# A change to a kernel

A Trainium2 kernel in Tile. Each change is traced through the code before it is run; then its result is given, and at the end why.

## The inputs

From the reference program:

~~~python
D_MODEL = 1024
BATCH = 1
SEQ = 512
DEPTH = 2
CHUNK = 64
N_MIXERS = 2
N_CONV_LAYERS = (DEPTH + 1) // 2
N_SSD_LAYERS = DEPTH // 2
N_MOD = 6
EPS = 1e-6
SC_WIDTH = 3
M_EXPAND = 2
M_D_INNER = M_EXPAND * D_MODEL
M_HEAD_DIM = 64
M_N_HEADS = M_D_INNER // M_HEAD_DIM
M_N_GROUPS = 8
M_HEADS_PER_GROUP = M_N_HEADS // M_N_GROUPS
M_D_STATE = 128
M_CONV_WIDTH = 4
M_CONV_DIM = M_D_INNER + 2 * M_N_GROUPS * M_D_STATE
M_IN_DIM = M_D_INNER + M_CONV_DIM + M_N_HEADS
SSD_CHUNK = CHUNK
D_FF = -(-8 * D_MODEL // (3 * 256)) * 256
kernel_name = "hybrid_shortconv_ssd_streaming_trunk"
_drawn_inputs = setup_inputs
def setup_inputs(seed: int = 0) -> dict:
    key = jax.random.key(seed)
    ks = jax.random.split(key, 20)
    f32 = jnp.float32
    nrm = lambda k, shape, scale: jax.random.normal(k, shape, f32) * scale
    dt_init = jnp.exp(jax.random.uniform(ks[11], (N_SSD_LAYERS, M_N_HEADS), f32,
                                         np.log(1e-3), np.log(1e-1)))
    return {
        "x": nrm(ks[0], (BATCH, SEQ, D_MODEL), 1.0),
        "c": nrm(ks[1], (BATCH, D_MODEL), 1.0),
        "ada_w": nrm(ks[2], (D_MODEL, DEPTH * N_MOD * D_MODEL), 0.5 * D_MODEL ** -0.5),
        "ada_b": nrm(ks[3], (DEPTH * N_MOD * D_MODEL,), 0.02),
        "norm_g": 1.0 + nrm(ks[4], (DEPTH, 4, D_MODEL), 0.02),
        "a_w_in": nrm(ks[5], (N_CONV_LAYERS, D_MODEL, 3 * D_MODEL), D_MODEL ** -0.5),
        "a_conv_w": nrm(ks[6], (N_CONV_LAYERS, SC_WIDTH, D_MODEL), SC_WIDTH ** -0.5),
        "a_w_out": nrm(ks[7], (N_CONV_LAYERS, D_MODEL, D_MODEL), D_MODEL ** -0.5),
        "m_w_in": nrm(ks[8], (N_SSD_LAYERS, D_MODEL, M_IN_DIM), D_MODEL ** -0.5),
        "m_conv_w": nrm(ks[9], (N_SSD_LAYERS, M_CONV_WIDTH, M_CONV_DIM), M_CONV_WIDTH ** -0.5),
        "m_conv_b": nrm(ks[10], (N_SSD_LAYERS, M_CONV_DIM), 0.02),
        "m_dt_bias": dt_init + jnp.log(-jnp.expm1(-dt_init)),
        "m_a_log": jnp.log(jax.random.uniform(ks[12], (N_SSD_LAYERS, M_N_HEADS), f32, 1.0, 16.0)),
        "m_d": 1.0 + nrm(ks[13], (N_SSD_LAYERS, M_N_HEADS), 0.1),
        "m_norm_g": 1.0 + nrm(ks[14], (N_SSD_LAYERS, M_D_INNER), 0.02),
        "m_w_out": nrm(ks[15], (N_SSD_LAYERS, M_D_INNER, D_MODEL), M_D_INNER ** -0.5),
        "f_w_in": nrm(ks[16], (DEPTH, D_MODEL, 2 * D_FF), D_MODEL ** -0.5),
        "f_w_out": nrm(ks[17], (DEPTH, D_FF, D_MODEL), D_FF ** -0.5),
    }
def setup_inputs(seed=0):
    import zlib
    import numpy as np
    out = dict(_drawn_inputs(seed))
    spreads = {}
    factors = {'norm_g': 2.715, 'm_conv_b': 8.0, 'm_d': 28.264, 'm_norm_g': 42.831}
    for name, (base, spread) in spreads.items():
        noise = np.random.default_rng([zlib.crc32(name.encode()), seed]).standard_normal(out[name].shape)
        drawn = base * np.exp(spread * noise) if base else spread * noise
        out[name] = __import__('jax').numpy.asarray(drawn.astype(out[name].dtype))
    for name, factor in factors.items():
        out[name] = (out[name] * factor).astype(out[name].dtype)
    return out
~~~

## The kernel

This version passes the check below. Parts that the changes do not touch are left out, as marked.

~~~python
from contextlib import ExitStack
import concourse.bass as bass
import concourse.tile as tile
from concourse import mybir
from concourse.masks import make_identity, make_upper_triangular
from concourse._compat import with_exitstack
F32 = mybir.dt.float32
F32R = mybir.dt.float32r
AF = mybir.ActivationFunctionType
ALU = mybir.AluOpType
AX = mybir.AxisListType
PSUM = bass.MemoryType.PSUM
DRAM = bass.MemoryType.DRAM
P = 128
T = 512
# ... lines 16 to 18 left out
NF = DFF // P
# ... lines 20 to 26 left out
HALVES = (slice(0, 256), slice(256, 512))
FULL = slice(0, 512)
MUL, ADD, SUB = ALU.mult, ALU.add, ALU.subtract
# ... lines 30 to 36 left out
):
# ... lines 38 to 45 left out
    wst_p = ctx.enter_context(tc.tile_pool(name="wst", bufs=2))
# ... lines 47 to 105 left out
    def ada_fold(acc, dst):
        dve.tensor_reduce(dst, acc.rearrange("p (b r) -> p b r", r=32), axis=AX.X, op=ADD, apply_transpose=True)
    def ada_fin(col0, part, bank=aux_ps):
# ... lines 109 to 112 left out
        for b in range(4):
            r = slice(b * 32, (b + 1) * 32)
# ... lines 115 to 120 left out
        elif kind == 2:
# ... lines 122 to 127 left out
    def ada_stage(j0, n, stage):
        res = []
        for b in range(2):
            c0 = b * D + j0 * P
            parts = []
            for q in range(n):
                st = stage()
                rows = slice(q * D // n, (q + 1) * D // n)
                dma(st, ada_w[rows, c0:c0 + n * P].rearrange("(k p) f -> p k f", p=P))
                parts.append(st)
            res.append(parts)
# ... lines 139 to 165 left out
    def split_w(src, dst, nk):
        act.copy(dst[:, 0, :nk, :], src)
        dve.tensor_tensor(dst[:, 1, :nk, :], src, dst[:, 0, :nk, :].bitcast(F32), SUB)
    def load_w(srcs, nk=KD, k0=0, later=None):
# ... lines 170 to 175 left out
        for b in range(o // P):
# ... lines 177 to 180 left out
            else:
                later.append((lambda sw=sw, w=w: act.copy(w[:, 0, :nk, :], sw),
                              lambda sw=sw, w=w: dve.tensor_tensor(w[:, 1, :nk, :], sw,
                                                                   w[:, 0, :nk, :].bitcast(F32), SUB)))
            res.append(w)
        return res
    def load_wo(m, hf, k0, nk, later=None, stage=None):
        src = m[k0 * P:(k0 + nk) * P, hf * T:(hf + 1) * T].rearrange("(k p) f -> p k f", p=P)
        if stage is None:
            st = wst_p.tile([P, 4, T], F32, tag="wst", name="wsto")
            dma(st[:, :nk, :], src)
        res = []
        for k in range(0, nk, 2):
# ... lines 194 to 196 left out
            else:
                sk = stage()
                dma(sk, src[:, k:k + 2, :])
            if later is None:
                split_w(sk, w, 2)
            else:
                later.append(lambda sk=sk, w=w: split_w(sk, w, 2))
            res += [(k0 + k, w, 0), (k0 + k + 1, w, 1)]
        return res
    def load_lead(srcs, tile4, later=None):
# ... lines 207 to 215 left out
        for b in range(o // P):
            parts = [tile4([P, 2, 4, P], F32R, "whl4") for _ in range(2)]
            for i, w in enumerate(parts):
                def op(w=w, src=st[:, 4 * i:4 * i + 4, b * P:(b + 1) * P]):
                    split_w(src, w, 4)
                if later is None:
                    op()
                else:
                    later.append(op)
            res.append(parts)
# ... lines 226 to 228 left out
    def mm3(dst, w, kk, a, sl, start, stop):
        pe.matmul(dst, w_at(w, 0, kk), a[:, 0, sl], start=start, stop=False)
        pe.matmul(dst, w_at(w, 0, kk), a[:, 1, sl], start=False, stop=False)
        pe.matmul(dst, w_at(w, 1, kk), a[:, 0, sl], start=False, stop=stop)
# ... lines 233 to 263 left out
    def make_h(s, j, hj, src, sl):
# ... lines 265 to 267 left out
        def value():
            us.append(t2("u")[:, :n])
            dve.tensor_scalar(us[0], src, acol[:, s * 8 + j:s * 8 + j + 1], mods[:, q:q + 1], MUL, ADD)
        return (value, lambda: act.activation(hj[:, 0, sl], src, AF.Identity, bias=mods[:, q:q + 1],
                                       scale=acol[:, s * 8 + j:s * 8 + j + 1]),
                lambda: dve.tensor_tensor(hj[:, 1, sl], us[0], hj[:, 0, sl].bitcast(F32), SUB))
# ... lines 274 to 291 left out
""".split()
    LATE = 3
    def out_begin(s, w, get_act, K, gg, xn_tile, first, lead, after, stage=None):
        ys = [None, None]
        mk = (mm_ps, aux_ps) if first == "mm" else (aux_ps, mm_ps)
        def mm_tiles(hf, ks, tiles, get=get_act):
            for k, wt, kk in ks:
                a = get(k)
                for t in tiles:
                    tk = slice(t * P, (t + 1) * P)
# ... lines 302 to 320 left out
        class Boundary:
# ... lines 322 to 329 left out
            def cols(self, hf):
                return slice(hf * T, (hf + 1) * T)
# ... lines 332 to 349 left out
            def rt1(self, _, t):
                st = self.st[t]
                st["s1"] = small(1)
                act.activation(st["s1"], st["s2"][:, 1:2], AF.Sqrt, bias=st["b1"], scale=1.0 / D)
            def rc1(self, _, t):
                dve.reciprocal(self.st[t]["s1"], self.st[t]["s1"])
            def x(self, hf, t):
                c = self.cols(hf)
                dve.scalar_tensor_tensor(xt[t][:, c], self.yg[hf, t], self.st[t]["s1"], xt[t][:, c], MUL, ADD)
                if s == 3:
                    dma(out[0, t * P:(t + 1) * P, c], xt[t][:, c])
            def x_end(self):
                for q, put in zip(HALVES, (dma_s, dma)):
                    c = slice(T + q.start, T + q.stop)
                    dve.scalar_tensor_tensor(xt[3][:, c], self.yg[1, 3][:, q], self.st[3]["s1"], xt[3][:, c], MUL, ADD)
                    put(out[0, 3 * P:, c], xt[3][:, c])
            def xs(self, hf, t):
# ... lines 367 to 369 left out
                src, ss = xt[t][:, self.cols(hf)], st["s4"][:, hf:hf + 1]
                if (hf, t) == (1, 3):
                    dve.scalar_tensor_tensor(self.xn[t][hf], src, 1.0, src, MUL, MUL, accum_out=ss)
                else:
                    act.activation(self.xn[t][hf], src, AF.Square, accum_out=ss)
# ... lines 375 to 384 left out
            def xn_(self, hf, t):
                dst, src, r = self.xn[t][hf], xt[t][:, self.cols(hf)], self.st[t]["s3"]
                if hf == 0:
                    act.activation(dst, src, AF.Copy, scale=r)
                else:
                    dve.tensor_scalar(dst, src, r, None, MUL)
# ... lines 391 to 397 left out
            def u_(self, hi, j):
                u = self.u[hi, j] = tmp.tile([P, 256], F32, tag="uh", name="u", bufs=2)
                src = self.pt[hi, j // 2][:, j % 2 * 256:(j % 2 + 1) * 256]
                o = (s + 1) * 8 + j
                a, b = acol[:, o:o + 1], mods[:, (s + 1) * 24 + j:(s + 1) * 24 + j + 1]
                if j // 2 % 2 == 1:
                    dve.tensor_scalar(u, src, a, b, MUL, ADD)
                else:
                    act.activation(u, src, AF.Identity, bias=b, scale=a)
            def hi(self, hi, j):
                act.copy(self.h[j][:, 0, HALVES[hi]], self.u[hi, j])
            def lo(self, hi, j):
                sl = HALVES[hi]
                dve.tensor_tensor(self.h[j][:, 1, sl], self.u[hi, j], self.h[j][:, 0, sl].bitcast(F32), SUB)
# ... lines 412 to 420 left out
            def rest(self, i):
                for kk in range(2, KD):
                    mm3(self.acc[i][:, HALVES[1]], self.ws[i], kk, self.h[kk], HALVES[1], False, kk == KD - 1)
# ... lines 424 to 429 left out
        def finish(tail=None, ws=None):
# ... lines 431 to 443 left out
            return bd.h, [bd.acc[i] for i in range(6)], bd.rest, more
# ... lines 445 to 457 left out
    with ExitStack() as ph:
        ada_p.append(ph.enter_context(tc.tile_pool(name="adap", bufs=3, reuse_waits="tile")))
# ... lines 460 to 485 left out
        def lead_load(kp, step=2):
            st = lead_src[kp] = wst_p.tile([P, 2, 768], F32, tag="wst", name="wst_l")
            for k in range(0, 2, step):
                yield
                for i, c0 in enumerate((D, 2 * D, 0)):
# ... lines 491 to 498 left out
        def lead_split(kp, ks, q, part):
            w, src = lead[kp][q], lead_src[kp][:, ks, (slice(0, T), slice(T, 768))[q]]
            if part == 0:
                act.copy(w[:, 0, ks, :], src)
            else:
                dve.tensor_tensor(w[:, 1, ks, :], src, w[:, 0, ks, :].bitcast(F32), SUB)
# ... lines 505 to 533 left out
        def busy(dst, n):
            for _ in range(n):
                pe.matmul(dst, ident, ident, start=True, stop=True)
# ... lines 537 to 543 left out
        with tc.manual_schedule(engines={PE_ENGINE, mybir.EngineType.SP, mybir.EngineType.Activation,
# ... lines 545 to 566 left out
            rows_stat(0, slice(0, D), dve, ss[:, 0:1])
# ... lines 568 to 570 left out
            rows_scale(0, slice(0, D), dve)
# ... lines 572 to 574 left out
            rows_stat(1, slice(0, D), act, ss[:, 1:2])
            rows_root(1, ss[:, 1:2])
            rows_recip(1)
            rows_scale(1, slice(0, D), act)
# ... lines 579 to 582 left out
            rows_stat(2, slice(0, D), dve, ss[:, 2:3])
            rows_root(2, ss[:, 2:3])
            s2, b1 = small(2), small(1)
            rows_stat(3, slice(0, T), dve, s2[:, 0:1])
            rows_stat(3, slice(T, D), act, s2[:, 1:2])
            dve.tensor_scalar(b1, s2[:, 0:1], 1.0 / D, EPS, MUL, ADD)
            rows_recip(2)
            rows_scale(2, slice(0, D), dve)
# ... lines 591 to 598 left out
            rows_scale(3, slice(0, T), dve)
            rows_scale(3, slice(T, D), act)
            for j in range(KD - 1):
                turn(3, j)
            lead_ps = [None] * 6
            hdo = {}
            def acc_of(i):
                if lead_ps[i] is None:
                    lead_ps[i] = (aux_ps if i < 2 else mm_ps)("li")
                return lead_ps[i]
# ... lines 609 to 614 left out
            def step(name):
# ... lines 616 to 618 left out
                elif name == "q7":
                    xtr.append(aux_ps("xtr"))
# ... lines 621 to 624 left out
                elif kind == "A":
# ... lines 626 to 634 left out
                elif kind in "ETR":
                    next(mods_[int(i)])
                elif kind in "uHl":
# ... lines 638 to 640 left out
                    hdo[j]["uHl".index(kind)]()
                elif kind == "w":
# ... lines 643 to 645 left out
                    lead_split(kk // 2, slice(kk % 2, kk % 2 + 1) if kk < 2 else slice(0, 2),
                               "lb".index(name[2]), "cs".index(name[1]))
# ... lines 648 to 650 left out
                elif name[:2] == "k0" and name[2] in "abc":
                    kmm(0, int(name[3]), ("abc".index(name[2]),))
# ... lines 653 to 661 left out
            def ada_begin(n):
                quarters.extend((c0, kh) for c0 in ada_sets[:n] for kh in range(4))
                del ada_sets[:n]
# ... lines 665 to 669 left out
            def ada_load():
                if quarters:
# ... lines 672 to 674 left out
                    ada_st.append((c0, kh, st))
            def ada_steps():
                n = 0
                while ada_st:
# ... lines 679 to 683 left out
                    for k in range(2):
                        ada_madd(acc, st[:, k, :], kh * 2 + k)
                        if k:
                            ada_load()
                            if kh == 3:
                                ada_fold(acc, part[:, n % 2 * 16:n % 2 * 16 + 16])
                                if n % 2:
                                    fins.append(ada_fin(c0 - 512, part, mm_ps if len(fins) == 2 else aux_ps))
# ... lines 692 to 715 left out
            def gate_b(j, psb):
# ... lines 717 to 719 left out
                acts.append(a)
                return lambda: dve.tensor_tensor(a[:, 1, :], u, a[:, 0, :].bitcast(F32), SUB)
# ... lines 722 to 726 left out
            gate_c(0, lead_ps[0])
            split(0)
            gate_c(1, lead_ps[1])
            gate_v(0, lead_ps[2])
            split(1)
            gate_v(1, lead_ps[3])
            taps(0)
            lows = [gate_b(0, lead_ps[4])]
            taps(1)
            lows.append(gate_b(1, lead_ps[5]))
# ... lines 737 to 739 left out
            for k in range(18):
# ... lines 741 to 743 left out
                elif k == 14:
                    ops = next(parts[0])
                    splits += [(op,) for op in ops]
                tiles.append(in_chunk(ws[k], h))
                if i == 0 and k:
                    lows.append(gate_b(jp - 1, tiles[k - 1]))
                elif i in (1, 2):
                    gate_c(jp + i - 1, tiles[k - 1])
                elif i in (3, 4):
                    gate_v(jp + i - 3, tiles[k - 1])
                    taps(jp + i - 3)
                elif i == 5:
                    lows.append(gate_b(jp, tiles[k - 1]))
# ... lines 757 to 773 left out
                if k == 13:
                    ggs.append(make_gg(0, gg_tile))
# ... lines 776 to 789 left out
            tail.append(load_wo(w_out0, 1, KD - 4, 4, todo[4], ada_tile))
# ... lines 791 to 798 left out
        h, lead_ps, rest, more = begun
# ... lines 800 to 802 left out
        def gate(f, pst):
            gates[f] = t2("g")
            act.activation(gates[f], pst, AF.Silu)
        def up(f, pst):
            g, a = gates[f], act_tile(f"ff{f}")
            dve.tensor_mul(g, pst, g)
            act.copy(a[:, 0, :], g)
            acts.append(a)
            lows.append(lambda: dve.tensor_tensor(a[:, 1, :], g, a[:, 0, :].bitcast(F32), SUB))
# ... lines 812 to 820 left out
        def sums(n):
            for _ in range(n):
                have = len(fins)
                next(madds, None)
                if len(fins) > have:
                    todo.append(ada_end(have))
        with tc.manual_schedule(engines={PE_ENGINE, mybir.EngineType.SP, mybir.EngineType.Activation,
# ... lines 828 to 830 left out
            for i, f in ((0, 0), (2, 0), (1, 1), (3, 1), (4, 2), (5, 3)):
                rest(i)
                if i in (2, 3):
                    up(f, lead_ps[i])
                    sums(1)
                    low_parts()
                else:
                    gate(f, lead_ps[i])
# ... lines 839 to 842 left out
            for k in range(2 * NF - 6):
                if k % 2 == 0 and k < 2 * NF - 10:
                    load_pair(k // 2 + 1)
                elif k == 2 * NF - 10:
                    ops = next(parts[0])
                    splits += [(op,) for op in ops]
                tiles.append(in_chunk(ws[k], h))
# ... lines 850 to 852 left out
                if j < 2 and k > 2:
                    gate(4 + 2 * q + j, tiles[k - 1])
                elif k:
                    up(2 + 2 * q + j, tiles[k - 1])
# ... lines 857 to 860 left out
                if k == 2 * NF - 12:
                    ggs.append(make_gg(1, gg_tile))
            up(NF - 1, tiles[-1])
# ... lines 864 to 872 left out
        h, lead_ps, rest, wz1 = begun
        assert not ada_sets and not quarters
    with ExitStack() as ph:
# ... lines 876 to 893 left out
        def dt_steps(raw):
# ... lines 895 to 926 left out
            dve.tensor_tensor(z, pc[:, P:2 * P], cs2, SUB)
# ... lines 928 to 948 left out
        def conv4(pst, cidx, dst):
# ... lines 950 to 956 left out
            act.activation(dst, u, AF.Silu)
# ... lines 958 to 960 left out
        class Group:
# ... lines 962 to 970 left out
            def weights(self, i):
# ... lines 972 to 974 left out
                elif i == 1:
# ... lines 976 to 979 left out
            def conv(self, i, pst):
                g = self.g
                dst, c = ((self.xs[0], 2 * g), (self.xs[1], 2 * g + 1), (self.bt, 16 + g), (self.ct, 24 + g))[i]
                return conv4(pst, c, dst)
# ... lines 984 to 991 left out
            def step_a(self):
# ... lines 993 to 1017 left out
                for cc in range(NCH):
                    sl = slice(cc * P, (cc + 1) * P)
# ... lines 1020 to 1027 left out
            def states(self):
# ... lines 1029 to 1036 left out
                for cc, src in ((1, ps01[:, 1, :]), (2, ps2[:, 0, :])):
                    dve.tensor_tensor(hv(prev[:, cc, :]), hv(prev[:, cc - 1, :]),
                                      dec[:, 4 * g:4 * g + 4, cc].unsqueeze(2).to_broadcast([P, 4, HD]), MUL)
                    dve.tensor_add(prev[:, cc, :], prev[:, cc, :], src)
            def e_sub(self, q):
                e = self.e[:, 2 * q:2 * q + 2]
                for hh in range(2):
                    for cc in range(NCH):
                        sl = slice(cc * P, (cc + 1) * P)
                        hd = 4 * self.g + 2 * q + hh
                        dve.tensor_scalar(e[:, hh, sl], e[:, hh, sl], cs_tok[:, hd, cc:cc + 1], 0.0,
                                          SUB, ALU.min)
# ... lines 1049 to 1057 left out
            def step_c(self, q):
                g = self.g
                pyo = aux_ps("yo")
                for cc in range(1, NCH):
                    sl = slice(cc * P, (cc + 1) * P)
# ... lines 1063 to 1065 left out
                for cc in range(NCH):
                    sl = slice(cc * P, (cc + 1) * P)
# ... lines 1068 to 1087 left out
                ygs.append(y0)
            def split_sq(self):
# ... lines 1090 to 1092 left out
                dve.tensor_tensor(lo, self.accg, hi.bitcast(F32), SUB)
# ... lines 1094 to 1111 left out
        def y_act(k):
# ... lines 1113 to 1116 left out
            dve.tensor_tensor(a[:, 1, :], ygs[k], a[:, 0, :].bitcast(F32), SUB)
# ... lines 1118 to 1127 left out
        with tc.manual_schedule(engines={PE_ENGINE, mybir.EngineType.Activation, mybir.EngineType.DVE}):
            cur, nxt, nn = Group(0), Group(1), Group(2)
            nxt.weights(0)
            convs = [cur.conv(i, lead_ps[1 + i]) for i in range(4)]
            rest(0)
            raw = dt_raw(lead_ps[0])
            rest(1)
# ... lines 1135 to 1139 left out
            rest(2)
# ... lines 1141 to 1144 left out
            rest(3)
            next(convs[2])
            rest(4)
            next(convs[3])
            rest(5)
# ... lines 1150 to 1161 left out
            cur.project_z(0, lead_ps[5])
# ... lines 1163 to 1167 left out
            for i in range(2):
                conv2.append(nxt.project(i))
# ... lines 1170 to 1178 left out
            conv2.append(nxt.project(2))
# ... lines 1180 to 1189 left out
            conv2.append(nxt.project(3))
# ... lines 1191 to 1206 left out
            for g in range(1, NG - 1):
# ... lines 1208 to 1231 left out
                conv2.append(nxt.project(2))
# ... lines 1233 to 1237 left out
                conv2.append(nxt.project(3))
# ... lines 1239 to 1267 left out
            ops = next(parts[0])
            for op in ops[:3]:
                op()
            cur.step_a()
            for op in ops[3:]:
                op()
            next(parts[0])
            for q in range(2):
                cur.e_mul(q)
            for op in next(parts[0]):
                op()
            cur.states()
            next(parts[0])
            for op in next(parts[0]):
                op()
            ops = next(parts[1])
            for op in ops[:5]:
                op()
            cur.step_cc()
            next(parts[0])
            cur.sums()
            cur.root()
            cur.norm()
        for op in ops[5:]:
            op()
        with tc.manual_schedule(engines={PE_ENGINE}):
            next(parts[1])
            core.close()
            bp.append(ph.enter_context(tc.tile_pool(name="bp", bufs=13, reuse_waits="tile")))
            gg2.append(make_gg(2, lambda: tile4b([P, D], F32, "gg")))
            begun = out_finish(parts)
    PRODUCTS = (("A", "b11", "a11"), ("B", "b21", "a12"), ("C", "b22", "a12"), ("A", "b22", "a11"),
                ("D", "b12", "s1"), ("A", "b11", "a21"), ("A", "b21", "a22"))
    with ExitStack() as ph:
        fo = ph.enter_context(tc.tile_pool(name="fo", bufs=3, reuse_waits="tile"))
        fb = ph.enter_context(tc.tile_pool(name="fb", bufs=1, reuse_waits="tile"))
        h, lead_ps, rest, more = begun
        w1, w2 = f_w_in[1], f_w_out[1]
        NP = NF // 2
        gates = {}
        tq = [fb.tile([P, 2, 2, 4, 256], F32R, tag=f"w2t{i}", name=f"tq{i}") for i in range(2)]
        sums_w = fb.tile([P, 2, 2, 4, P], F32, tag="w2t2", name="sg")
        raw = fb.tile([P, NF, T], F32, tag="raw", name="raw")
        s1t = fb.tile([P, NP, 256], F32, tag="s1t", name="s1t")
        units = [(0, 1), (2, 3)] + [(p,) for p in range(4, NP)]
        unit_of = {p: i for i, u in enumerate(units) for p in u}
        rows_of = {}
        def w2_rows(p, n=1):
            return w2[2 * p * P:(2 * p + 2 * n) * P, :].rearrange("(i c p) f -> p i c f", p=P, c=2)
        def w2_tile(i):
            n = len(units[i])
            if i < 3:
                t = fb.tile([P, n, 2, D], F32, tag=f"w2t{i}", name=f"w2t{i}")
            else:
                t = wst_p.tile([P, 1, 2, D], F32, tag="wst", name="w2s")
            rows_of[i] = (t[:, :, 0, :], t[:, :, 1, :])
        def w2_load(i, *names):
            u = units[i]
            for name in names:
                r, c = int(name[1]) - 1, int(name[2]) - 1
                dma(b_(i, name), w2_rows(u[0], len(u))[:, :, r, c * T:(c + 1) * T])
        def b_(i, name, q=None):
            t = rows_of[i][int(name[1]) - 1][:, :, slice(0, T) if name[2] == "1" else slice(T, D)]
            return t if q is None else t[:, q, :]
        def a_(name, p, n=1):
            if name == "s1":
                return s1t[:, p:p + n, :]
            c = int(name[2]) - 1
            v = raw[:, 2 * p:2 * (p + n), :].rearrange("p (i c) t -> p i c t", c=2)
            return v[:, :, c, slice(0, 256) if name[1] == "1" else slice(256, T)]
# ... lines 1338 to 1351 stand in the diff
        UN = 16
        LO, HI = HALVES
        FACTORS = {"P1": ("X", 0, "A"), "P2": ("X", 4, "B"), "P3": ("S", 0, "C"), "P4": ("Z", 4, "A"),
                   "P5": ("Y", 0, "C"), "P6": ("Y", 4, "A"), "P7": ("Z", 0, "A")}
        staged, wts, banks, outs = {}, {}, {}, {}
        def w1_cols(u, f, kh=None):
            c0 = u % 2 * DFF + (4 + u // 2 * 2 + f) * P
            rows = slice(0, D) if kh is None else slice(kh * T, (kh + 1) * T)
            return w1[rows, c0:c0 + P].rearrange("(k p) f -> p k f", p=P)
        def add_(dst, src):
            pool.dma_start(dst, src, accum_op=ADD)
        def fetch(u):
            st, sg = wst_p.tile([P, 16, P], F32, tag="wst", name="wsu"), sums_w[:, u % 2]
            staged[u] = st, sg
            if u < UN:
                dma(sg[:, 0], w1_cols(u, 1, 0))
                dma(sg[:, 1], w1_cols(u, 1, 1))
            if u:
                dma(st[:, 8:12, :], w1_cols(u - 1, 1, 0))
            dma(st[:, 0:8, :], w1_cols(u, 0))
            if u:
                dma(st[:, 12:16, :], w1_cols(u - 1, 1, 1))
            if u < UN:
                add_(flat2(sg[:, 0]), flat2(sg[:, 1]))
            if u:
                add_(flat2(st[:, 8:12, :]), flat2(staged[u - 1][0][:, 0:4, :]))
        def flat2(ap):
            return ap.rearrange("p k f -> p (k f)")
        def split(dst, src):
            act.copy(dst[:, 0], src)
            dve.tensor_tensor(dst[:, 1], src, dst[:, 0].bitcast(F32), SUB)
        def whole():
            return whl_p.tile([P, 2, 8, P], F32R, tag="whl", name="whl")
        def split_x(u):
            wts["X", u] = whole()
            split(wts["X", u], staged[u][0][:, 0:8, :])
        def split_y(u):
            wts["Y", u] = whole()
            split(wts["Y", u], staged[u][1].rearrange("p s k f -> p (s k) f"))
        def split_z(u):
            wts["Z", u] = whole()
            split(wts["Z", u], staged[u + 1][0][:, 8:16, :])
        def split_s(u):
            wts["S", u] = fo.tile([P, 2, 4, P], F32R, tag="ao", name="wss")
            split(wts["S", u], staged[u][0][:, 4:8, :])
        def sum_y(u):
            st, sg = staged[u]
            dve.tensor_add(sg[:, 1], sg[:, 0], st[:, 0:4, :])
        def sum_s(u):
            st, sg = staged[u]
            dve.tensor_add(st[:, 4:8, :], sg[:, 1], st[:, 4:8, :])
        def moving(q, k, hl):
            if q in ("P1", "P2"):
                return h[k + (4 if q == "P2" else 0)][:, hl, LO]
            if q == "P3":
                return h[4 + k][:, hl, HI]
            i = ("P5", "P6", "P7", "P4").index(q)
            return tq[i // 2][:, i % 2, hl, k, :]
        def product(u, q):
            kind, k0, r = FACTORS[q]
            if q in ("P1", "P5", "P2"):
                banks[r, u] = (aux_ps if r == "B" else mm_ps)(f"s{r}")
            dst, w = banks[r, u][:, LO], wts[kind, u]
            for k in range(4):
                for i, (wl, al) in enumerate(((0, 0), (0, 1), (1, 0))):
                    pe.matmul(dst, w[:, wl, k0 + k, :], moving(q, k, al), skip_group_check=True,
                              start=q in ("P1", "P5", "P2") and k == 0 and i == 0, stop=k == 3 and i == 2)
        def out_of(u, f):
            if (u, f) not in outs:
                outs[u, f] = raw[:, 4 + u // 2 * 2 + f, :] if u % 2 else t2("g")
            return outs[u, f]
        def keep(u, r, f, part):
            act.copy(out_of(u, f)[:, part], banks[r, u][:, LO])
        def c11(u):
            dve.tensor_add(out_of(u, 0)[:, LO], banks["B", u][:, LO], out_of(u, 0)[:, LO])
        def c12(u):
            o, f = out_of(u, 0), 4 + u // 2 * 2
            dve.tensor_add(o[:, HI], banks["C", u][:, LO], o[:, HI])
            if u % 2:
                dve.tensor_mul(o, o, gates[f])
            else:
                gates[f] = o
                act.activation(o, o, AF.Silu)
        def c22(u):
            o = out_of(u, 1)
            dve.scalar_tensor_tensor(o[:, HI], banks["A", u][:, LO], -1.0, o[:, HI], MUL, SUB)
            if u % 2 == 0:
                act.activation(o[:, HI], o[:, HI], AF.Silu)
        def c21(u):
            o, f = out_of(u, 1), 5 + u // 2 * 2
            act.activation(o[:, LO], banks["A", u][:, LO], AF.Copy if u % 2 else AF.Silu, scale=-1.0)
            if u % 2:
                dve.tensor_mul(o, o, gates[f])
                raw_done(f)
            else:
                gates[f] = o
        even = list(range(NP))
        odd = [4, 0, 1, 2, 3] + list(range(5, NP))
        steps = [(i, p) for i in range(7) for p in (odd if i % 2 else even)]
        NT = (len(steps) + 1) // 2
        w_of, a_of = {}, {}
        def w_prep(n):
            w = whl_p.tile([P, 2, 2, T], F32R, tag="whl", name="whlo")
            part = steps[2 * n:2 * n + 2]
            us = {unit_of[p] for _, p in part}
            if len(us) == 1 and len(part) == 2:
                todo = [(slice(0, 2), b_(us.pop(), PRODUCTS[part[0][0]][1]))]
            else:
                todo = [(slice(q, q + 1), b_(unit_of[p], PRODUCTS[i][1])[:, units[unit_of[p]].index(p):][:, :1])
                        for q, (i, p) in enumerate(part)]
            for sl, srcw in todo:
                act.copy(w[:, 0, sl, :], srcw)
                dve.tensor_tensor(w[:, 1, sl, :], srcw, w[:, 0, sl, :].bitcast(F32), SUB)
            w_of[n] = w
        def a_prep(n):
            a = fo.tile([P, 2, 2, 256], F32R, tag="ao", name="ao")
            part = steps[2 * n:2 * n + 2]
            if len(part) == 2 and part[0][0] == part[1][0] and part[1][1] == part[0][1] + 1:
                todo = [(slice(0, 2), part[0], 2)]
            else:
                todo = [(slice(q, q + 1), st, 1) for q, st in enumerate(part)]
            for sl, (i, p), m in todo:
                srca = a_(PRODUCTS[i][2], p, m)
                act.copy(a[:, 0, sl, :], srca)
                dve.tensor_tensor(a[:, 1, sl, :], srca, a[:, 0, sl, :].bitcast(F32), SUB)
            for _, (i, p), m in todo:
                if i == 0:
                    dve.tensor_tensor(a_("a11", p, m), a_("s1", p, m), a_("a11", p, m), SUB)
                elif i == 1:
                    dve.tensor_add(a_("a12", p, m), a_("a12", p, m), a_("a11", p, m))
            a_of[n] = a
        bank = {}
        def products(tiles):
            for sub in range(2):
                for n in tiles:
                    for q, (i, p) in enumerate(steps[2 * n:2 * n + 2]):
                        r = PRODUCTS[i][0]
                        if r not in bank:
                            bank[r] = [(mm_ps if r == "C" else aux_ps)(f"c{r}{t}") for t in range(2)]
                        first = i == {"A": 0, "B": 1, "C": 2, "D": 4}[r] and p == (odd if i % 2 else even)[0]
                        last = p == (odd if i % 2 else even)[-1]
                        w, a, tk = w_of[n], a_of[n], slice(sub * P, (sub + 1) * P)
                        for k, (hl, al) in enumerate(((0, 0), (1, 0), (0, 1))):
                            pe.matmul(bank[r][sub], a[:, al, q, tk], w[:, hl, q, :],
                                      start=first and k == 0, stop=last and k == 2, skip_group_check=True)
        with tc.manual_schedule(engines={PE_ENGINE, mybir.EngineType.SP, mybir.EngineType.Activation,
# ... lines 1498 to 1507 stand in the diff
                add_(b_(i, "b21"), b_(i, "b22"))
            va = wst_p.tile([P, 4, T], F32, tag="wst", name="va")
            vb = [fo.tile([P, 2, T], F32, tag="ao", name="vb") for _ in range(2)]
            fetch(0)
# ... lines 1512 to 1565 stand in the diff
                if u + 2 <= UN:
                    fetch(u + 2)
                elif last:
                    tail = []
                    n12 = load_w([(w1, 21 * P, P), (w1, DFF + 20 * P, P)], later=tail)
                product(u, "P1")
# ... lines 1572 to 1580 stand in the diff
                keep(u, "A", 0, LO)
# ... lines 1582 to 1587 stand in the diff
                    product(v, "P4")
                c11(u)
                split_z(u)
                if not last:
                    sum_y(u + 1)
                    sum_s(u + 1)
                product(u, "P6")
                if u:
                    c21(v)
                if last:
                    for op in tail[0]:
                        op()
                    n3 = load_w([(w1, DFF + 21 * P, P)], later=tail)
                else:
                    split_y(u + 1)
                product(u, "P3")
                keep(u, "A", 0, HI)
                if not last:
                    split_s(u + 1)
            u = UN - 1
            w2_tile(0)
            w2_load(0, "b11", "b21")
            w2_tile(2)
            w2_load(2, "b11", "b21", "b22", "b12")
            w2_load(0, "b22", "b12")
            tiles = [in_chunk(wts["X", UN], h)]
            c12(u)
            for op in tail[1]:
                op()
            product(u, "P7")
            gate(20, tiles[0])
            tiles.append(in_chunk(n12[0], h))
            c22(u)
            for op in tail[2]:
                op()
            product(u, "P4")
            gate(21, tiles[1])
            w2_tile(1)
            w2_load(1, "b11")
            w2_tile(3)
            w2_load(3, "b11")
            tiles.append(in_chunk(n12[1], h))
            c21(u)
# ... lines 1631 to 1636 stand in the diff
            w2_load(1, "b21")
# ... lines 1638 to 1643 stand in the diff
            late = range(5, len(units))
            for i in late:
                w2_load(i, "b11")
            w2_load(3, "b21")
            w2_load(4, "b21")
            for i in late:
                w2_load(i, "b21")
            for i in (1, 3, 4, *late):
                w2_load(i, "b22", "b12")
            for n in (2, 3):
                w_prep(n)
            a_prep(2)
            for i in (0, 2, 1, *range(3, len(units))):
                t1(i)
            st = [{"s2": small(2), "s1": small(1), "b1": small(1)} for _ in range(4)]
            spare = {n: rows_of[i][0][:, 0, T:] for n, i in
                     (("junk", 3), ("gg0", 5), ("gg1", 6), ("c22_0", 7), ("c22_1", 8))}
            gg = (spare["gg0"], spare["gg1"])
            got = {}
            def square(t, part, src):
                act.activation(spare["junk"], src, AF.Square, accum_out=st[t]["s2"][:, part:part + 1])
            def mean(t):
                dve.tensor_scalar(st[t]["b1"], st[t]["s2"][:, 0:1], 1.0 / D, EPS, MUL, ADD)
            def root(t):
                act.activation(st[t]["s1"], st[t]["s2"][:, 1:2], AF.Sqrt, bias=st[t]["b1"], scale=1.0 / D)
                dve.reciprocal(st[t]["s1"], st[t]["s1"])
            def gated(src, hf, dst):
                dve.tensor_mul(dst, src, gg[hf])
                return dst
            def x_new(t, hf, yg, parts=(FULL,), puts=(dma,)):
                for c, put in zip(parts, puts):
                    cx = slice(hf * T + c.start, hf * T + c.stop)
                    dve.scalar_tensor_tensor(xt[t][:, cx], yg[:, c], st[t]["s1"], xt[t][:, cx], MUL, ADD)
                    put(out[0, t * P:(t + 1) * P, cx], xt[t][:, cx])
            def behind(n):
# ... lines 1679 to 1688 stand in the diff
                        act.copy(got["11", t], bank["A"][t])
                    elif n == 10:
                        dve.tensor_add(got["11", t], got["11", t], bank["B"][t])
                    elif n == 16:
                        got["12", t] = t2("c12")
                        act.copy(got["12", t], bank["C"][t])
                    elif n == 21:
                        dve.tensor_tensor(got["12", t], got["12", t], bank["A"][t], SUB)
                    elif n == 27:
                        dve.tensor_add(got["12", t], got["12", t], bank["D"][t])
                        got["22", t] = spare[f"c22_{t}"]
                        act.copy(got["22", t], bank["D"][t])
                    elif n in (29, 30):
                        if t == n - 29:
                            square(t, 0, got["11", t])
                            square(t, 1, got["12", t])
                    elif n == 32:
                        dve.tensor_tensor(got["22", t], got["22", t], bank["A"][t], SUB)
                    elif n == 34:
                        square(2 + t, 0, got["22", t])
                        mean(t)
                        mean(2 + t)
                    elif n == 35:
                        root(t)
                        gated(got["22", t], 1, got["22", t])
                if n == 35:
                    for t in range(2):
                        for hf, c in enumerate(("11", "12")):
                            x_new(t, hf, gated(got[c, t], hf, got[c, t]))
            for n in range(NT - 3):
                products([n])
                if n < 34:
                    behind(n)
                if n == 26:
                    for hf in range(2):
                        dma(gg[hf], gate_d[3, 4 * hf:4 * hf + 4].rearrange("j p -> (j p)").partition_broadcast(P))
                if n + 4 < NT:
                    w_prep(n + 4)
                if n + 3 < NT:
                    a_prep(n + 3)
                if n >= 34:
                    behind(n)
            products(range(NT - 3, NT))
            for t in range(2):
                square(2 + t, 1, bank["A"][t])
                yg = gated(bank["A"][t], 0, t2("yg"))
                root(2 + t)
                if t == 0:
                    x_new(2, 0, yg)
                    x_new(2, 1, got["22", 0])
                else:
                    x_new(3, 1, got["22", 1])
                    x_new(3, 0, yg, HALVES, (dma_s, dma))
_INS = ['x', 'c', 'ada_w', 'ada_b', 'norm_g', 'a_w_in', 'a_conv_w', 'a_w_out', 'm_w_in', 'm_conv_w',
        'm_conv_b', 'm_dt_bias', 'm_a_log', 'm_d', 'm_norm_g', 'm_w_out', 'f_w_in', 'f_w_out']
_OUTS = [((1, 512, 1024), 'float32')]
def kernel(**inputs):
    import numpy as _np
    import concourse.bacc as _bacc
    import concourse.tile as _tile
    from concourse import mybir as _mybir
    from concourse.bass_utils import run_bass_kernel_spmd as _run
    nc = _bacc.Bacc("TRN2", target_bir_lowering=False, num_devices=1, dynamic_dma_scratch_size=1024)
    arrays, args = {}, []
    for name in _INS:
        a = _np.ascontiguousarray(inputs[name])
        arrays[f"in_{name}_dram"] = a
        args.append(nc.dram_tensor(f"in_{name}_dram", a.shape, _mybir.dt.from_np(a.dtype), kind="ExternalInput").ap())
    for i, (shape, dtype) in enumerate(_OUTS):
        dt = _mybir.dt.from_np(_np.dtype(dtype))
        args.append(nc.dram_tensor(f"out_{i}_dram", shape, dt, kind="ExternalOutput").ap())
# ... lines 1760 to 1764 left out
~~~

## The check

Each version is built for the chip and then run in the instruction-level simulator with its race detector on. The run must end, and the outputs must be finite and agree with the reference within bounds. A version can fail by a data race, a semaphore race, a deadlock, NaN or inf, wrong values, a read of memory that it has not written, or a refusal by the build. The simulator fills memory that was never written with NaN and refuses most reads of bytes that still belong to an earlier tile. Tile gives a tile its slot at its first write; tiles of one tag take their slots in the order in which the code first writes them, while other ready work may be reordered; a deadlock over slots is found when the kernel is built.

## Change 1, to the kernel above

~~~diff
--- before.py
+++ after.py
@@ -1338,14 +1338,20 @@
         def gate(f, pst):
             gates[f] = t2("g")
             act.activation(gates[f], pst, AF.Silu)
-        def s13(p, n):
-            dve.tensor_tensor(a_("s1", p, n), a_("a21", p, n), a_("a22", p, n), SUB)
-            dve.tensor_tensor(a_("a21", p, n), a_("a11", p, n), a_("a21", p, n), SUB)
+        pending = []
         def raw_done(f):
             if f % 4 == 3:
-                s13(f // 2 - 1, 2)
+                p, n = f // 2 - 1, 2
             elif f == NF - 1:
-                s13(f // 2, 1)
+                p, n = f // 2, 1
+            else:
+                return
+            pending.append(lambda: dve.tensor_tensor(a_("s1", p, n), a_("a21", p, n), a_("a22", p, n), SUB))
+            pending.append(lambda: dve.tensor_tensor(a_("a21", p, n), a_("a11", p, n), a_("a21", p, n), SUB))
+        def s13(n=1):
+            for op in pending[:n]:
+                op()
+            del pending[:n]
         def up(f, pst):
             dve.tensor_mul(raw[:, f, :], pst, gates[f])
             raw_done(f)
@@ -1498,10 +1504,12 @@
                                          mybir.EngineType.DVE, mybir.EngineType.Pool}):
             def t1(i):
                 add_(b_(i, "b12"), b_(i, "b11"))
-            def t3(p):
-                i = unit_of[p]
-                q = units[i].index(p)
-                pool.tensor_tensor(b_(i, "b11", q), b_(i, "b22", q), b_(i, "b11", q), SUB)
+            def t3_load(i):
+                for q, p in enumerate(units[i]):
+                    dma_s(b_(i, "b11", q), w2_rows(p)[:, 0, 0, T:])
+            def t3(i):
+                for q, p in enumerate(units[i]):
+                    add_(b_(i, "b11", q), w2_rows(p)[:, 0, 1, T:])
             def t2_(i):
                 add_(b_(i, "b22"), b_(i, "b12"))
             def t4(i):
@@ -1512,54 +1520,61 @@
             def value(j):
                 dst = va[:, j, :] if j < 4 else vb[j // 2 - 2][:, j % 2, :]
                 dve.tensor_add(dst, h[j][:, 0, :].bitcast(F32), h[j][:, 1, :].bitcast(F32))
-            def t_low(dst, src, sign=1.0):
+            def t_hi(dst, src, sign=1.0):
                 act.activation(dst[0], src, AF.Copy, scale=sign)
+            def t_lo(dst, src, sign=1.0):
                 if sign == 1.0:
                     dve.tensor_tensor(dst[1], src, dst[0].bitcast(F32), SUB)
                 else:
                     dve.scalar_tensor_tensor(dst[1], src, sign, dst[0].bitcast(F32), MUL, SUB)
             def tq_of(i, ks):
                 return [tq[i // 2][:, i % 2, hl, ks, :] for hl in range(2)]
-            def t_one():
-                dve.tensor_tensor(va[:, :, LO], va[:, :, LO], va[:, :, HI], SUB)
-                t_low(tq_of(0, slice(0, 4)), va[:, :, LO])
-            def t_two(b):
-                k = slice(2 * b, 2 * b + 2)
+            one, three = tq_of(0, slice(0, 4)), tq_of(2, slice(0, 4))
+            half = [slice(2 * b, 2 * b + 2) for b in range(2)]
+            def t_four(b):
+                k = half[b]
+                dve.tensor_tensor(vb[b][:, :, LO], vb[b][:, :, HI], vb[b][:, :, LO], SUB)
+                t_hi(tq_of(3, k), vb[b][:, :, LO])
+                t_lo(tq_of(3, k), vb[b][:, :, LO])
+            rest(0)
+            gate(0, lead_ps[0])
+            for j in range(4):
+                value(j)
+            dve.tensor_tensor(va[:, :, LO], va[:, :, LO], va[:, :, HI], SUB)
+            t_hi(one, va[:, :, LO])
+            rest(2)
+            value(4)
+            value(5)
+            t_lo(one, va[:, :, LO])
+            rest(1)
+            value(6)
+            value(7)
+            for b, k in enumerate(half):
                 dve.tensor_tensor(va[:, k, HI], vb[b][:, :, HI], va[:, k, HI], SUB)
                 dve.tensor_add(vb[b][:, :, HI], vb[b][:, :, HI], va[:, k, LO])
-                t_low(tq_of(1, k), vb[b][:, :, HI], -1.0)
-            def t_three():
-                t_low(tq_of(2, slice(0, 4)), va[:, :, HI])
-            def t_four(b):
-                k = slice(2 * b, 2 * b + 2)
-                dve.tensor_tensor(vb[b][:, :, LO], vb[b][:, :, HI], vb[b][:, :, LO], SUB)
-                t_low(tq_of(3, k), vb[b][:, :, LO])
-            for i, f in ((0, 0), (2, 0), (1, 1), (3, 1), (4, 2), (5, 3)):
-                rest(i)
-                if i in (2, 3):
-                    up(f, lead_ps[i])
-                else:
-                    gate(f, lead_ps[i])
-                if i == 1:
-                    for j in range(4):
-                        value(j)
-                elif i == 3:
-                    t_one()
-                elif i == 4:
-                    for j in range(4, 8):
-                        value(j)
+                t_hi(tq_of(1, k), vb[b][:, :, HI], -1.0)
+            gate(1, lead_ps[1])
+            t_hi(three, va[:, :, HI])
+            rest(3)
+            for b, k in enumerate(half):
+                t_lo(tq_of(1, k), vb[b][:, :, HI], -1.0)
+            t_lo(three, va[:, :, HI])
+            fetch(1)
+            rest(4)
+            gate(2, lead_ps[4])
+            split_x(0)
+            sum_y(0)
+            rest(5)
+            gate(3, lead_ps[5])
             acc = in_chunk(more[0], h)
-            split_x(0)
-            for b in range(2):
-                t_two(b)
-            sum_y(0)
+            up(0, lead_ps[2])
             split_y(0)
-            t_three()
-            fetch(1)
+            up(1, lead_ps[3])
             acc2 = in_chunk(more[1], h)
             sum_s(0)
+            split_s(0)
             up(2, acc)
-            split_s(0)
+            t_four(0)
             for u in range(UN):
                 v = u - 1
                 last = u == UN - 1
@@ -1572,9 +1587,8 @@
                 if u:
                     c12(v)
                 else:
+                    t_four(1)
                     up(3, acc2)
-                    for b in range(2):
-                        t_four(b)
                 split_x(u + 1)
                 if u:
                     product(v, "P7")
@@ -1582,6 +1596,7 @@
                 product(u, "P5")
                 if u:
                     c22(v)
+                    s13()
                 product(u, "P2")
                 keep(u, "C", 1, HI)
                 if u:
@@ -1631,6 +1646,7 @@
             a_prep(0)
             w_prep(0)
             tiles.append(in_chunk(n3[0], h))
+            s13(2)
             up(20, tiles[2])
             w2_tile(4)
             w2_load(4, "b11")
@@ -1638,6 +1654,7 @@
             a_prep(1)
             w_prep(1)
             up(21, tiles[3])
+            s13(2)
             ht = [hp.tile([P, 1, D], F32, tag=f"h{j}", name=f"w2h{j}") for j in range(KD)]
             for i in range(5, len(units)):
                 rows_of[i] = (ht[2 * (i - 5)], ht[2 * (i - 5) + 1])
@@ -1679,10 +1696,12 @@
                 for i, u in enumerate(units):
                     if n - 8 == u[-1] // 2:
                         t2_(i)
-                if 14 <= n < 14 + NP:
-                    t3(n - 14)
-                    if n - 14 < len(units):
-                        t4(n - 14)
+                    if n == 13 + i:
+                        t3_load(i)
+                    if n == 15 + i:
+                        t3(i)
+                    if n == 18 + i:
+                        t4(i)
                 for t in range(2):
                     if n == 5:
                         got["11", t] = t2("c11")
~~~

### Trace

1. The diff, hunk by hunk.
 - `raw_done` now queues two DVE lambdas in `pending`, and `s13(n)` drains them (`raw`, `s1t`).
 - `t3` on Pool becomes `t3_load`, a `dma_s` from `w2` in DRAM into `b11`, plus an accumulating `add_` from DRAM.
 - `t_low` splits into `t_hi` (ACT) and `t_lo` (DVE). The prologue is reordered: `rest`, `gate`, `value`, tq work, `fetch(1)`, `split_x(0)`, `up(0)`, `up(1)`. Touched: `va` (tag wst), `vb` (tag ao), `tq`, `t2("g")`, `lead_ps`, whl.
 - `t_four(0)` moves before the loop and `t_four(1)` before `up(3, acc2)`.
 - `s13()` goes after `c22(v)`; `s13(2)` appears before `up(20)` and after `up(21)`.
 - `behind` runs `t3_load`, `t3`, `t4` at n = 13+i, 15+i, 18+i.

2. Do the lambdas bind late? `p` and `n` are locals of each `raw_done` call and a call makes one pair, so each pair keeps its own values. `del pending[:n]` follows the loop over the same slice. Binding is sound.

3. When is each pair drained? D_FF = 2816, so NF = 22 and NP = 11. Pairs arise for f = 3, 7, 11, 15, 19, 21.
 - f=3 comes from `up(3, acc2)` at u=0 and drains at u=1 and u=2.
 - f=7 comes from `c21(3)` at u=4, after that trip's `s13()`, and drains at u=5, 6.
 - f=11 arises at u=8, drained at 9, 10; f=15 at u=12, drained at 13, 14.
 - f=19 comes from `c21(15)` after the loop, drained by the first `s13(2)`. f=21 comes from `up(21)`, drained by the second.

4. Are they drained before use? `a_prep(0)` reads a11 and s1 for p=0,1 (the f=3 pair) and then overwrites a11. The second lambda must see the old a11, and it ran at u=2. `a_prep(1)` takes p=2,3 (u=6). `a_prep(2)` takes p=4,5 (u=10) and follows `up(21)`. p=8,9 and 10 are read by tiles 4 and 5, prepared in the products loop after both `s13(2)`. All sources precede their readers.

5. Is the new b11 the same value? `t1` makes b12' = b12+b11, `t2_` makes b22' = b22+b12', and the old `t3` made b22'−b11 = b22+b12. The new one loads `w2_rows(p)[:, 0, 0, T:]`, which is original b12, and adds `w2_rows(p)[:, 0, 1, T:]`, original b22. Equal, with less rounding. Both sides are [128, 512] F32, and DRAM data is untouched by the in-place SBUF sums.

6. Timing of b11. 77 steps give NT = 39. Product 0 reads b11 in tiles 0 to 5, all prepared long before n=13; `t1` reads b11 before the loop. Product 5 spans steps 55 to 65. Step 55 is p=4 (unit 2) in tile 27, prepared at n=23; unit 2's `t3` is at 17. p=0 and 1 are tile 28 at n=24, with `t3` at 15. p=10 is unit 8, tile 32 at n=28, with `t3` at 23. Nine units end load at 21, `t3` at 23, `t4` at 26. Product 6 first reads b21 at `w_prep(33)`, n=29. `t4` reads b22, finished by `t2_` at n=8..13. The schedule fits throughout.

7. Could the accumulate overtake the load? The Trainium skill's DMA page says two DMAs are not ordered by a queue, and that any accumulating DMA must wait for the earlier one's semaphore. Here both name the tile region `b_(i, "b11", q)`, write then read-modify-write, an ordinary tracked dependency, and Tile generates that wait. Legality: accumulation belongs on GpSimd, and `add_` issues through `pool.dma_start`; no cast occurs. Closed by `pool.dma_start(dst, src, accum_op=ADD)`.

8. Do spares alias it? `spare` takes `rows_of[i][0][:, 0, T:]`, the b12 columns; b11 is `:T` of that row. The load reads DRAM, not that buffer. The gate load at n=26 follows `w_prep(27)` at n=23, the last b12 read.

9. The tq arithmetic. `va` LO becomes LO−HI, then `t_hi(one)`, later `t_lo(one)`; nothing rewrites va LO between. Per b: va HI = vb HI−va HI, vb HI += va LO, `t_hi` with −1; the later `t_lo` with −1 reads unchanged vb HI. `three` reads va HI after both b. `t_four` uses updated vb HI, as before. tq[3] is first read by P4 of v=0 at u=1, after `t_four(1)`; tq[0] and tq[1] by P5 and P6 at u=0, already written.

10. Does the early `fetch(1)` starve? wst has two slots: `fetch(0)`'s st and `va`. `fetch(1)` needs va's, whose last reader is `t_lo(three, va[:, :, HI])`, immediately before it; `t_four` touches only vb. Its accumulates read `staged[0][0][:, 0:4]`, which `sum_s(0)` does not write (it writes 4:8). Its `sums_w` half is index 1, apart from `sum_y(0)`'s. For ao with three bufs, two vb and `split_s(0)` fill it; `split_s(1)` gets a slot that `t_four(0)` frees.

11. Four gates now live before `up(0)`: does `t2("g")` suffice? Its count is left out. The loop already holds (0,1), (2,0), (2,1) at once: `keep(2, "C", 1, HI)` precedes `c21(1)`, which begins with an ACT instruction queued behind that keep, so two slots would already deadlock and at least three exist. With three, ACT `gate(3)` waits for DVE `up(0)`. DVE before it holds `split_x(0)`'s low part and `sum_y(0)`, which need only ACT work ahead of `gate(3)` and DMAs. `up(0)` needs `rest(2)` and gate 0. No cycle forms.

12. PSUM: lead_ps[2] and [3] stay live until `up(0)` and `up(1)`. `in_chunk(more[0])` on PE may wait for a bank, but `gate(2)`, `gate(3)` and `up(0)` depend on no later PE work; `up(1)` follows `split_y(0)`, which needs ACT, DMA and a whl slot. The next question is that slot.

13. whl: `split_x(0)` now precedes `rest(5)` and `in_chunk(more[0])`. The pool size and the storage of the lead weights are left out. The loop holds X(u), Y(u), Z(v) and then X(u+1), so several slots exist; `more` holds two, and if the leads also used whl, `rest(0)` to `rest(4)` have released theirs on PE without waiting on this ACT copy. `split_y(0)` can take what `acc` frees. No printed line closes a loop.

14. Weighing: nothing found is certain to fail. Riskiest is the DRAM accumulate over freshly loaded b11, closed by the tracked region and Pool issue; next is the gate slot pressure, closed by step 11. Residual doubt lies in unseen pool sizes, which would appear as a build-time deadlock. The forecast is that it should pass.

Verdict before the run: it passes the check (chance of passing: 81 in 100).

### Result

The version passed the check. It also gave the right result on a Trainium2 chip.

## Why change 1 passed

A near version read memory that it had not written, or went out of bounds:

~~~text
RuntimeError: Attempt to read data for sbuf tensor s1t_8560 (id: 985) accessed memory that's potentially conflicting with
  - cbm_7553 (line 889, id: 847)
  - prev_7639 (line 889, id: 858)
~~~

From that version to this one:

~~~diff
--- before.py
+++ after.py
@@ -1634,5 +1634,4 @@
             tiles.append(in_chunk(n12[0], h))
             c22(u)
-            s13(2)
             for op in tail[2]:
                 op()
@@ -1648,4 +1647,5 @@
             w_prep(0)
             tiles.append(in_chunk(n3[0], h))
+            s13(2)
             up(20, tiles[2])
             w2_tile(4)
~~~

It holds because each queued pair has a drain after the call that queues it. NF is 22, so `c21(15)` queues the pair for f = 19 (p = 8, 9) and `up(21)` queues the pair for f = 21 (p = 10). The first `s13(2)` stands after `c21(u)`, just before `up(20, tiles[2])`, so it empties the f = 19 pair. The second, after `up(21, tiles[3])`, then finds only the f = 21 pair. The deciding rule is in the code: `for op in pending[:n]` runs what is queued at that moment, oldest first, and an early call does nothing.

In the near version the first `s13(2)` stood after `c22(u)`, before `c21(u)`. The f = 15 pair was already drained at u = 13 and 14, so that call found an empty list. The one after `up(21, tiles[3])` then took the f = 19 pair, and the f = 21 pair was never issued. The `s1` slice of p = 10 stayed unwritten, with bytes last owned by `cbm` and `prev`, which the message reports for `s1t`. The message does not name the reading instruction; likely it is the `a_("s1", p, m)` operand in `a_prep(5)`, which holds step 10 and is issued at n = 2.

The trace in hindsight. The forecast was right. Step 3 decided it: f = 19 "drained by the first `s13(2)`" and f = 21 by the second, which is the placement the near version lacks. Step 4 closed the readers. Recounted: 77 steps, NT = 39, nine units, `t3` at n = 15 to 23, `w_prep(32)` at n = 28, `w_prep(33)` at n = 29. Step 14 ranked the DRAM accumulate and gate slots as riskiest and did not name the drain placement. Steps 11 to 13 rest partly on left-out pool sizes; the pass settles their slot doubts for the build, and the chip gave the right result.

To carry over. When immediate work becomes a queue drained a fixed number at a time, list each append and each drain in issue order, and check after the last append that nothing is left and that every drain precedes the first read of its result.
